# A change to a kernel

A Trainium2 kernel in raw Bass. Each change is traced through the code before it is run; then its result is given, and at the end why.

## The inputs

From the reference program:

~~~python
D_MODEL = 1024
BATCH = 1
SEQ = 1024
DEPTH = 2
N_MIXERS = 2
EPS = 1e-6
A_EXPAND = 2
A_WIDTH = A_EXPAND * D_MODEL
A_CHUNK = 128
A_HEADS = 16
A_HEAD_DIM = A_WIDTH // A_HEADS
B_GROUPS = ((128, 1), (512, 4), (2048, 16))
B_N_GROUPS = len(B_GROUPS)
B_HEADS = 16
B_HEAD_DIM = 64
B_WIDTH = B_HEADS * B_HEAD_DIM
B_QKV = B_N_GROUPS * 3 * B_WIDTH
B_TOTAL_HEADS = B_N_GROUPS * B_HEADS
REL_BUCKETS = 32
REL_EXACT = 8
REL_MAX_DISTANCE = 1024
N_A_LAYERS = (DEPTH + 1) // 2
N_B_LAYERS = DEPTH // 2
NEG_INF = -1e30
DEPTH_2 = 1
N_META = 16
CHUNK = 128
PAD = CHUNK - N_META
HEAD_DIM = 64
SB_HEADS = 4
SB_W = SB_HEADS * HEAD_DIM
SSD_HEADS = 8
SSD_W = SSD_HEADS * HEAD_DIM
SSD_GROUPS = 2
SSD_STATE = 128
SSD_CONV = 4
SSD_CONV_DIM = SSD_W + 2 * SSD_GROUPS * SSD_STATE
HG_HEADS = 4
HG_DK = 64
HG_DV = 64
HG_W = HG_HEADS * HG_DV
D_MIX = SB_W + SSD_W + HG_W
D_FF = 4 * D_MODEL
TINY = 1e-30
_first_inputs = second_inputs
_narrow_inputs = second_inputs
def setup_inputs(seed=0):
    out = dict(first_inputs(seed))
    for name, value in second_inputs(seed + 1).items():
        if name != "x":
            out[name + "_2"] = value
    return out
def setup_inputs(seed=0):
    import zlib
    import numpy as np
    out = dict(_drawn_inputs(seed))
    spreads = {}
    factors = {'ssd_D_2': 29.437}
    for name, (base, spread) in spreads.items():
        noise = np.random.default_rng([zlib.crc32(name.encode()), seed]).standard_normal(out[name].shape)
        drawn = base * np.exp(spread * noise) if base else spread * noise
        out[name] = jnp.asarray(drawn.astype(out[name].dtype))
    for name, factor in factors.items():
        out[name] = (out[name] * factor).astype(out[name].dtype)
    return out
~~~

## The kernel

This version passes the check below. Parts that the changes do not touch are left out, as marked.

~~~python
from contextlib import ExitStack
import numpy as np
import concourse.bass as bass
import concourse.mybir as mybir
F32 = mybir.dt.float32
F32R = mybir.dt.float32r
ACT = mybir.ActivationFunctionType
ALU = mybir.AluOpType
AX = mybir.AxisListType
P = 128
T = 1024
D = 1024
KT = D // P
EPS = 1e-6
HALF = 512
# ... lines 16 to 30 left out
    def sem(self, name):
        self.used.append(self.nc.alloc_semaphore(f"{self.name}_{name}"))
        return self.used[-1]
# ... lines 34 to 37 left out
def wait(eng, sem, value):
    if isinstance(value, int) and value <= 0:
        return
    eng.wait_ge(sem, value)
# ... lines 42 to 50 left out
        self.eng, self.sem, self.base, self.n = eng, sem, 0, 0
# ... lines 52 to 59 left out
class Stream:
    def __init__(self, st, buffers):
        self.nc, self.raw, self.hi, self.lo, self.uses, self.ran = st.nc, [], [], [], [], []
        self.loaded, self.hi_done, self.lo_done, self.multiplied = [], [], [], []
        for b in range(buffers):
            self.buffer(st, b)
    def buffer(self, st, b):
        self.raw.append(st.sb(f"w_raw{b}", [P, KT * P]))
        self.hi.append(st.sb(f"w_hi{b}", [P, KT * P], F32R))
        self.lo.append(st.sb(f"w_lo{b}", [P, KT * P], F32R))
        for sems, name in ((self.loaded, "loaded"), (self.hi_done, "hi_done"), (self.lo_done, "lo_done"), (self.multiplied, "multiplied")):
            sems.append(st.sem(f"w_{name}{b}"))
        self.uses.append(0)
        self.ran.append(0)
    def drop(self):
        for t in (self.raw, self.hi, self.lo, self.loaded, self.hi_done, self.lo_done, self.multiplied, self.uses, self.ran):
            t.pop()
    def passed(self, uses, ran):
        for b in range(len(self.raw)):
            self.uses[b] += uses[b]
            self.ran[b] += ran[b]
    def left(self, eng, b, n):
        wait(eng, self.multiplied[b], self.ran[b] + n)
    def load(self, sp, b, n, src, dst=None):
        n = self.uses[b] + n
        wait(sp, self.lo_done[b], n)
        sp.dma_start(self.raw[b][:, :] if dst is None else dst, src).then_inc(self.loaded[b], 16)
    def split_hi(self, act, b, n, free=None):
        act.wait_ge(self.loaded[b], 16 * (self.uses[b] + n) + 16)
        wait(act, *(free or (self.multiplied[b], self.ran[b] + n)))
        self.nc.scalar.activation(self.hi[b][:, :], self.raw[b][:, :], ACT.Copy).then_inc(self.hi_done[b], 1)
    def split_lo(self, dve, b, n):
        n = self.uses[b] + n
        dve.wait_ge(self.hi_done[b], n + 1)
        self.nc.vector.tensor_tensor(self.lo[b][:, :], self.raw[b][:, :], self.hi[b][:, :].bitcast(F32),
                                     ALU.subtract).then_inc(self.lo_done[b], 1)
    def split(self, pe, b, n):
        pe.wait_ge(self.lo_done[b], self.uses[b] + n + 1)
    def upper(self, pe, b, n):
        pe.wait_ge(self.hi_done[b], self.uses[b] + n + 1)
    def products(self, out, b, act_hi, act_lo, cols, ks=range(KT)):
        for k in ks:
            w = slice(k * P, k * P + P)
            for m, (wp, ap) in enumerate(((self.hi, act_hi), (self.lo, act_hi), (self.hi, act_lo))):
                last = self.nc.tensor.matmul(out, wp[b][:, w], ap[:, k, cols],
                                             start=(k == 0 and m == 0), stop=(k == KT - 1 and m == 2))
        return last
META = 16
U_SQ, U_SK = 8, 10
A_HEADS = 16
GROUPS = ((1, 1024), (4, 256), (16, 64))
WINDOW = 64
B_HEADS = 16
B_PAIRS = B_HEADS // 2
VEC = 384
BV = 3 * VEC
FAR = 1e30
REL_BUCKETS = 32
EXP_LN = "natural_log_exp_and_others"
SQRT_SET, GELU_SET = "sqrt_and_others", "gelu_apprx_tanh_and_others"
def over_same_bytes(nc, name, shape, dt=F32):
    with nc.sbuf_tensor(name, shape, dt) as t:
        return t
def block_tiles(nc, name, names):
    with Stage(nc, name) as st:
        return {n: tuple(st.sb(f"{n}_{part}", [P, KT // 2, HALF], F32R) for part in ("hi", "lo")) for n in names}
def half_tiles(nc, name):
    with Stage(nc, name) as st:
        return tuple(st.sb(part, [P, KT, HALF], F32R) for part in ("hi", "lo"))
def pair_tiles(nc):
    with Stage(nc, "ow") as st:
        st.sb("raw0", [P, KT * P])
        first = st.sb("first", [P, KT * P])
        spare = st.sb("spare", [P, HALF])
        st.sb("rest", [P, HALF])
        st.sb("raw1", [P, KT * P])
        second = st.sb("second", [P, KT * P])
        v = st.sb("v", [P, T])
        return first, second, spare, v
class Pairs:
    BLOCKS = ("a11", "s2", "s3", "a12", "s1", "a22", "s4")
    N = 7
    def __init__(self, st, slots, raws, spare):
        self.nc, self.raws, self.spare, self.slots = st.nc, raws, spare, slots
# ... lines 144 to 150 stand in the diff
        if name == "s1":
            return self.spare[:, :]
        return (second if name in ("s3", "a22") else first)[:, (HALF if name in ("a12", "a22", "s4") else 0):(KT * P if name in ("a12", "a22", "s4") else HALF)]
    def load(self, sp, j, one, two):
# ... lines 155 to 176 stand in the diff
            act.wait_ge(self.first_in[j % 2], 16 * (j // 2) + 16)
# ... lines 178 to 184 stand in the diff
        n = self.N * j + i
        dve.wait_ge(self.hi_done, n + 1)
        self.nc.vector.tensor_tensor(self.lo[n % self.slots][:, :], self.source(j, i), self.hi[n % self.slots][:, :].bitcast(F32),
                                     ALU.subtract).then_inc(self.lo_done, 1)
    def products(self, out, n, block, start, ks=range(KT // 2)):
        b = n % self.slots
        for k in ks:
            cols = slice(k * P, k * P + P)
            for m, (wp, ap) in enumerate(((self.hi, block[0]), (self.lo, block[0]), (self.hi, block[1]))):
                last = self.nc.tensor.matmul(out, wp[b][:, cols], ap[:, k, :], start=start and k == 0 and m == 0,
                                             stop=k == KT // 2 - 1 and m == 2, skip_group_check=True)
        return last
def gmlp(nc, a, w, hi, lo, x_kept, inv, vhat, y_dram, vecs, tiles, ident, ones, yo, norms, blocks, y_of, over_w):
    H = A_HEADS
    x = yo
    first_half, second_half = slice(0, HALF), slice(HALF, T)
    halves = (first_half, second_half)
    with Stage(nc, "ag") as st:
        with Stage(nc, "ae") as early:
            acc, squares = early.sb("acc", [P, T]), [early.sb(f"sq{b}", [P, T]) for b in range(2)]
        y_early = half_tiles(nc, "ye")
        blocks = dict(blocks)
        for name in ("b11", "t2"):
            blocks[name] = tuple(st.sb(f"{name}_{part}", [P, KT // 2, HALF], F32R) for part in ("hi", "lo"))
        with Stage(nc, "al") as late:
            gu, tg, th, sv = (late.sb(n, [P, T]) for n in ("gu", "tg", "th", "sv"))
            blocks["b22"] = tuple(late.sb(f"b22_{part}", [P, KT // 2, HALF], F32R) for part in ("hi", "lo"))
        with Stage(nc, "ao") as outs:
            sq = [outs.sb(f"sq{b}", [P, HALF]) for b in range(2)]
            scr = outs.sb("scr", [P, 3 * T])
            y_next = tuple(outs.sb(f"y_{part}", [P, KT, HALF], F32R) for part in ("hi", "lo"))
        vst = st.sb("vst", [P, 2, 4, KT, P])
        first, second, spare, v = over_w
        pairs = Pairs(st, 4, ((w.raw[0], w.raw[1]), (first, second)), spare)
        stats = st.sb("stats", [P, KT * 4, 6])
        n2, n3 = inv[:, first_half], inv[:, second_half]
        ws = ident
        bs = cbt = st.sb("bs", [P, P])
        gain = st.sb("gain", [P, KT])
        ln_g = st.sb("ln_g", [P, H])
        ln_b = st.sb("ln_b", [P, H])
        mv = st.sb("mv", [P, KT, 2])
        sd = st.sb("sd", [P, KT])
        rms_col = st.sb("rms_col", [P, KT])
        inv_col = st.sb("inv_col", [P, KT])
        rstd = st.sb("rstd", [P, KT])
        shift = st.sb("shift", [P, KT])
        eps = st.sb("eps", [P, 1])
        bank = [st.ps(f"bank{i}", [P, HALF]) for i in range(8)]
        bx, by, bz, bw = (b[:, :] for b in bank[0:4])
        z, sg, cs, total = bank[0:4], bank[4:6], bank[6], bank[7]
        s_x = st.sems("x_in", KT)
        s_norms = st.sem("norms_in")
        s_gain, s_eps, s_cst, s_lnp, s_hi, s_lo, s_sq, s_acc, s_tot, s_rms, s_icol, s_irow = (
            st.sem(n) for n in ("gain_in", "eps_s", "cst_in", "lnp_in", "hi_s", "lo_s", "sq_s", "acc_s", "tot_s", "rms_s", "icol_s", "irow_s"))
        s_bin_v, s_bmm, s_bv, s_bout, s_xin, s_ev, s_ysq, s_yacc, s_ytot, s_yln, s_inv = (
            st.sem(n) for n in ("bv_in", "bv_mm", "bv_s", "bv_out", "x_again", "y_out", "ysq_s", "yacc_s", "ytot_s", "yln_s", "inv_s"))
        s_vmm, s_gelu, s_bn, s_mv, s_sd, s_rstd, s_shift = (st.sem(n) for n in ("vmm", "gelu_s", "bn_s", "mv_s", "sd_s", "rstd_s", "shift_s"))
        s_vst = st.sems("v_stored", 2)
        s_vin, s_win, s_bin, s_vn, s_sg, s_cbt, s_th, s_th1, s_th2, s_s, s_y, s_yout = (
            st.sem(n) for n in ("v_in", "ws_in", "bs_in", "vn_s", "sg_s", "cbt_s", "th_s", "th1_s", "th2_s", "s_read", "y_s", "y_stored"))
        s_xn, s_sums, s_bhi, s_blo = (st.sem(n) for n in ("xn_s", "sums_s", "block_hi", "block_lo"))
        s_x11, s_n, s_c11, s_c12, s_c21, s_c22, s_gu = (st.sem(n) for n in ("x11_s", "n_s", "c11_s", "c12_s", "c21_s", "c22_s", "gu_s"))
        s_late, s_yhi, s_ylo = (st.sem(n) for n in ("late_in", "yhi_s", "ylo_s"))
        block = st.block()
        passes = [(0, (0, 1, 2, 3)), (0, (7, 4, 5, 6))] + [(f, tuple(range(KT))) for f in range(1, 4)]
        v_units = [(f, ms, kp, pi) for pi, (f, ms) in enumerate(passes) for kp in range(4)]
        NV = len(v_units)
        v_pairs = NV // 2
        order, count = {}, 0
        for f, ms in passes:
            for m in ms:
                count += 1
                order[f, m] = count
        outs = [(h, c) for h in range(2) for c in range(KT)]
        NO = len(outs)
        n_all = v_pairs + NO
        quarter = {"b11": (slice(0, 4), first_half), "t2": (slice(0, 4), first_half), "t4": (slice(0, 4), first_half),
                   "t3": (slice(0, 4), second_half), "t1": (slice(0, 4), second_half),
                   "b21": (slice(4, 8), first_half), "b22": (slice(4, 8), second_half)}
# ... lines 265 to 274 left out
        splits = [(0, k, 2) for k in range(0, H - 2, 2)] + [(0, H - 2, 1), (0, H - 1, 1)] + [(1, k, 2) for k in range(0, H, 2)]
# ... lines 276 to 284 left out
        def _(sp):
# ... lines 286 to 298 left out
            def load_pair(j):
                u = 24 * (j // KT) + 2 * (j % KT)
                pairs.load(sp, j, a["w_ug"][u], a["w_ug"][u + 1])
            def load_out(b, n):
                w.load(sp, b, v_pairs + n, a["w_ug"][24 * b + 16 + outs[n][1]])
# ... lines 304 to 317 left out
            for b in range(2):
                sp.wait_ge(w.lo_done[b], v_pairs)
            load_pair(0)
            for b in range(2):
                w.left(sp, b, v_pairs)
# ... lines 323 to 326 left out
            for j in range(H):
# ... lines 328 to 334 left out
                if j + 2 < H:
                    load_pair(j + 2)
            sp.wait_ge(pairs.lo_done, Pairs.N * (H - 1))
            for b in range(2):
                load_out(b, 0)
            for g in range(4):
                if g == 3:
                    sp.wait_ge(s_y, H)
                    sp.dma_start(y_dram[H - 1], th[:, second_half]).then_inc(s_yout, 16)
                sp.wait_ge(s_yout, 16 * (4 * g + 4))
                if g == 0:
                    sp.wait_ge(pairs.multiplied, Pairs.N * (H - 1) + 6)
# ... lines 347 to 361 left out
        def _(act):
# ... lines 363 to 370 left out
            def geluses(pi):
# ... lines 372 to 375 left out
                for m in ms:
                    if m == ms[-1]:
                        w.left(act, 1, 2 * pi + 2)
# ... lines 379 to 402 left out
            for u in range(3, NV):
# ... lines 404 to 419 left out
                if u == NV - 1:
                    for i in range(3):
                        pairs.split_hi(act, 0, i)
# ... lines 423 to 430 left out
            def value(j):
                act.wait_ge(pairs.multiplied, Pairs.N * j + 4)
# ... lines 433 to 436 left out
            def first_product(j):
                act.wait_ge(pairs.multiplied, Pairs.N * j + 1)
# ... lines 439 to 448 left out
            def y_upper(n):
                (y_hi, y_lo), raw = y_split(n)
                h, k, ne = splits[n]
                if h == 0:
                    act.wait_ge(s_y, k + ne)
                    act.wait_ge(pairs.multiplied, Pairs.N * (H - 1) + (2 if k < KT else 4))
                else:
                    act.wait_ge(s_late, 16 * (k // 4) + 16)
                    if k < KT:
                        act.wait_ge(pairs.multiplied, Pairs.N * H)
                    else:
                        w.left(act, 0, v_pairs + KT)
                nc.scalar.activation(y_hi, raw, ACT.Copy).then_inc(s_yhi, 1)
            w.left(act, 1, v_pairs)
            block_hi("t3")
            for j in range(H):
                last = j == H - 1
                pairs.split_hi(act, j, 3)
# ... lines 467 to 477 left out
                pairs.split_hi(act, j, 4)
# ... lines 479 to 482 left out
                pairs.split_hi(act, j, 5)
# ... lines 484 to 489 left out
                pairs.split_hi(act, j, 6)
# ... lines 491 to 496 left out
                if not last:
                    for i in range(3):
                        pairs.split_hi(act, j + 1, i)
                else:
                    for n in range(4, 7):
                        y_upper(n)
                    act.wait_ge(pairs.lo_done, Pairs.N * H)
                    for b in range(2):
                        w.split_hi(act, b, v_pairs)
                    y_upper(7)
            value_late(H - 1)
            gate(H - 1)
# ... lines 509 to 515 left out
            for n, (h, c) in enumerate(outs):
                w.split_hi(act, 0, v_pairs + n + 1)
# ... lines 518 to 522 left out
                w.split_hi(act, 1, v_pairs + n + 1)
# ... lines 524 to 533 left out
        def _(pe):
            for u, (f, ms, kp, pi) in enumerate(v_units):
# ... lines 536 to 566 left out
                last.then_inc(w.multiplied[b], 1)
# ... lines 568 to 587 left out
            for j in range(H):
                for i, (name, out, start) in enumerate(PRODUCTS):
                    n = Pairs.N * j + i
                    pe.wait_ge(pairs.lo_done, n + 1)
# ... lines 592 to 603 left out
                    if j == 0:
                        if start:
                            pe.wait_ge(s_gelu, order[3, {0: 0, 1: 1, 2: 2, 4: 3}[i]])
                        for c in range(2):
                            pe.wait_ge(s_blo, 2 * made.index(name) + c + 1)
                            last = pairs.products(out, n, blocks[name], start, range(2 * c, 2 * c + 2))
                    else:
                        last = pairs.products(out, n, blocks[name], start)
                    last.then_inc(pairs.multiplied, 1)
                gating(j)
            def out(n, b, ks):
                h, c = outs[n]
                for k in ks:
# ... lines 617 to 619 left out
                    for m, (wp, yp) in enumerate(((w.hi, y_hi), (w.lo, y_hi), (w.hi, y_lo))):
                        last = nc.tensor.matmul(z[n % 4][:, :], wp[b][:, ws_], yp[:, at, :], start=(k == 0 and m == 0), stop=(k == H - 1 and m == 2),
                                                skip_group_check=True)
                if ks[-1] in (KT - 1, H - 1):
                    last.then_inc(w.multiplied[b], 1)
# ... lines 625 to 629 left out
            lower, upper = tuple(range(KT)), tuple(range(KT, H))
            for n in range(NO):
                if n < 4:
                    pe.wait_ge((s_c11, s_n, s_c21, s_c12)[n], (H, 2 * H, H, H)[n])
                else:
                    pe.wait_ge(s_ysq, n - 3)
                w.split(pe, 0, v_pairs + n)
                out(n, 0, lower)
                if n == 1:
                    out(0, 1, upper[-1:])
                w.split(pe, 1, v_pairs + n)
                out(n, 1, upper[:-1] if n == 0 else upper)
                if n == 3:
                    pe.wait_ge(s_bin_v, 48)
                    pe.wait_ge(s_s, 2 * H)
                    pe.wait_ge(s_cbt, H)
                    for gr in range(3):
                        nc.tensor.matmul(bank[4 + gr][0:B_HEADS, 0:VEC], table[:, gr * B_HEADS:(gr + 1) * B_HEADS],
                                         hot[:, gr * VEC:(gr + 1) * VEC], start=True, stop=True).then_inc(s_bmm, 1)
                if n == KT:
                    sums(0)
            sums(1)
        @block.vector
        def _(dve):
            nc.vector.memset(eps[:, :], EPS).then_inc(s_eps, 1)
            dve.wait_ge(s_gain, 16)
            def part(k):
                dve.wait_ge(s_hi, k + 1)
                nc.vector.scalar_tensor_tensor(lo[:, k, :], x[:, k, :], gain[:, k:k + 1], hi[:, k, :].bitcast(F32),
                                               ALU.mult, ALU.subtract).then_inc(s_lo, 1)
            def add(k):
                dve.wait_ge(s_sq, k + 1)
                if k == 1:
                    nc.vector.tensor_tensor(acc[:, :], squares[0][:, :], squares[1][:, :], ALU.add).then_inc(s_acc, 1)
                else:
                    dve.wait_ge(s_acc, k - 1)
                    nc.vector.tensor_tensor(acc[:, :], acc[:, :], squares[k % 2][:, :], ALU.add).then_inc(s_acc, 1)
            def statistics(pi):
                f, ms = passes[pi]
                for m in ms:
                    dve.wait_ge(s_gelu, order[f, m])
                    nc.vector.bn_stats(stats[:, 4 * m + f, :], vst[:, f % 2, :, m, :]).then_inc(s_bn, 1)
            def norm(k):
                dve.wait_ge(s_irow, 1)
                nc.vector.scalar_tensor_tensor(x[:, k, :], x[:, k, :], gain[:, k:k + 1], inv[:, :], ALU.mult, ALU.mult).then_inc(s_xn, 1)
            def block_lo(name):
                for c in range(2):
                    dve.wait_ge(s_bhi, 2 * made.index(name) + c + 1)
                    nc.vector.tensor_tensor(blocks[name][1][:, 2 * c:2 * c + 2, :], part_of(name, c),
                                            blocks[name][0][:, 2 * c:2 * c + 2, :].bitcast(F32), ALU.subtract).then_inc(s_blo, 1)
            def combine(name, one, two, op):
                for c in range(2):
                    nc.vector.tensor_tensor(part_of(name, c), part_of(one, c), part_of(two, c), op).then_inc(s_sums, 1)
            w.split_lo(dve, 0, 0)
            part(0)
            part(1)
            w.split_lo(dve, 1, 0)
            add(1)
            for k in range(2, KT):
                part(k)
                if k == 5:
                    w.split_lo(dve, 0, 1)
                add(k)
            w.split_lo(dve, 1, 1)
            for u in range(3, NV):
                if u + 1 < NV:
                    w.split_lo(dve, (u + 1) % 2, (u + 1) // 2)
                if u == 3:
                    dve.wait_ge(s_rms, 1)
                    nc.vector.reciprocal(inv_col[:, :], rms_col[:, :]).then_inc(s_icol, 1)
                if u == 8:
                    dve.wait_ge(s_rms, 3)
                    nc.vector.reciprocal(inv[:, :], inv[:, :]).then_inc(s_irow, 1)
                if 9 <= u < 13:
                    for k in range(2):
                        norm(2 * (u - 9) + k)
                if u == 13:
                    dve.wait_ge(s_xn, KT)
                    combine("t3", "b22", "t3", ALU.subtract)
                if u == 14:
                    block_lo("b11")
                    dve.wait_ge(s_sums, 2)
                    dve.wait_ge(s_blo, 2)
                    combine("t2", "b11", "t3", ALU.add)
                if u == 16:
# ... lines 715 to 722 stand in the diff
                    pairs.split_lo(dve, 0, 2)
                if u % 4 == 3:
                    statistics(v_units[u][3])
            block_lo("t3")
            dve.wait_ge(s_bn, 8 * 4)
            for m in range(KT):
                last = nc.vector.bn_aggr(mv[:, m, :], stats[:, 4 * m:4 * m + 4, :])
            last.then_inc(s_mv, 1)
            dve.wait_ge(s_lnp, 32)
            def done(n):
                dve.wait_ge(pairs.multiplied, n)
            def gates(j):
                dve.wait_ge(s_sg, j + 1)
                dve.wait_ge(s_bin, 16 * j + 16)
                nc.vector.scalar_tensor_tensor(cbt[:, :], cs[:, 0:P], ln_b[:, j:j + 1], bs[:, :], ALU.mult, ALU.add).then_inc(s_cbt, 1)
                dve.wait_ge(s_cbt, j + 1)
                for h in range(2):
                    nc.vector.scalar_tensor_tensor(
                        sv[:, halves[h]].rearrange("p (m d) -> p m d", d=P),
                        sg[h][:, :].rearrange("p (m d) -> p m d", d=P), ln_g[:, j:j + 1],
                        cbt[:, :].rearrange("p (a d) -> p a d", a=1).broadcast_to([P, 4, P]), ALU.mult, ALU.add).then_inc(s_s, 1)
            def difference(j):
                done(Pairs.N * j + 2)
                dve.wait_ge(s_x11, j + 1)
                nc.vector.tensor_tensor(n2, n2, by, ALU.subtract).then_inc(s_n, 1)
            def last_value(j):
                done(Pairs.N * j + 7)
                nc.vector.tensor_tensor(gu[:, second_half], bw, n2, ALU.add).then_inc(s_c12, 1)
            def swish(j):
                dve.wait_ge(s_th, j + 1)
                nc.vector.scalar_tensor_tensor(th[:, :], th[:, :], 1.0, tg[:, :], ALU.add, ALU.mult).then_inc(s_th1, 1)
            def times_value(j):
                dve.wait_ge(s_th1, j + 1)
                dve.wait_ge(s_c11, j + 1)
                dve.wait_ge(s_gu, j + 1)
                nc.vector.scalar_tensor_tensor(th[:, :], th[:, :], -0.5, gu[:, :], ALU.mult, ALU.mult).then_inc(s_th2, 1)
            def result(j):
                dve.wait_ge(s_th2, j + 1)
                dve.wait_ge(s_s, 2 * j + 2)
                nc.vector.tensor_tensor(y_of["raw"][:, j, :], th[:, first_half], sv[:, first_half], ALU.mult)
                nc.vector.tensor_tensor(th[:, second_half], th[:, second_half], sv[:, second_half], ALU.mult).then_inc(s_y, 1)
            def y_lower(n):
                (y_hi, y_lo), raw = y_split(n)
                dve.wait_ge(s_yhi, n + 1)
                nc.vector.tensor_tensor(y_lo, raw, y_hi.bitcast(F32), ALU.subtract).then_inc(s_ylo, 1)
            for j in range(H):
                last = j == H - 1
                if j:
                    last_value(j - 1)
                pairs.split_lo(dve, j, 3)
                pairs.add_four(dve, j)
                if j == 0:
                    block_lo("b21")
                    difference(j)
                    dve.wait_ge(s_sums, 4)
                    dve.wait_ge(s_blo, 6)
                    combine("t1", "t2", "b22", ALU.subtract)
                    block_lo("t1")
                    dve.wait_ge(s_sums, 6)
                    combine("t4", "t2", "b21", ALU.subtract)
                pairs.split_lo(dve, j, 4)
                if j:
                    gates(j - 1)
                    difference(j)
                else:
                    dve.wait_ge(s_sd, 1)
                    nc.vector.reciprocal(rstd[:, :], sd[:, :]).then_inc(s_rstd, 1)
                    dve.wait_ge(s_rstd, 1)
                    nc.vector.scalar_tensor_tensor(shift[:, :], mv[:, :, 0:1].rearrange("p m a -> p (m a)"), -1.0,
                                                   rstd[:, :], ALU.mult, ALU.mult).then_inc(s_shift, 1)
                    block_lo("t4")
                pairs.split_lo(dve, j, 5)
                if j:
                    swish(j - 1)
                done(Pairs.N * j + 3)
                dve.wait_ge(s_n, 2 * j + 1)
                nc.vector.tensor_tensor(n3, bz, n2, ALU.add).then_inc(s_n, 1)
# ... lines 800 to 811 stand in the diff
                    for n in range(4):
                        y_lower(n)
                done(Pairs.N * j + 5)
                dve.wait_ge(s_n, 2 * j + 2)
                nc.vector.tensor_tensor(tg[:, second_half], bw, n3, ALU.add).then_inc(s_c22, 1)
                if not last:
                    pairs.split_lo(dve, j + 1, 1)
                if j:
                    result(j - 1)
                done(Pairs.N * j + 6)
                nc.vector.tensor_tensor(tg[:, first_half], bz, n2, ALU.add).then_inc(s_c21, 1)
                if not last:
                    pairs.split_lo(dve, j + 1, 2)
            for n in range(4, 7):
                y_lower(n)
            w.split_lo(dve, 0, v_pairs)
            last_value(H - 1)
            dve.wait_ge(s_sg, H)
            w.split_lo(dve, 1, v_pairs)
            y_lower(7)
            gates(H - 1)
            swish(H - 1)
            times_value(H - 1)
            result(H - 1)
            y_lower(8)
            for n, (h, c) in enumerate(outs):
                w.left(dve, 0, v_pairs + n + 1)
                w.split_lo(dve, 0, v_pairs + n + 1)
                if n in (2, 3, 4, 5):
                    y_lower(9 + n - 2)
                if n == KT - 1:
                    for i in range(4):
                        y_lower(13 + i)
                if n == 4:
                    dve.wait_ge(s_bin_v, 48)
                    for gr in range(3):
                        dve.wait_ge(s_bmm, gr + 1)
                        cols = slice(gr * VEC, (gr + 1) * VEC)
                        nc.vector.scalar_tensor_tensor(far[:, cols], bank[4 + gr][0:B_HEADS, 0:VEC], -1.0, far[:, cols],
                                                       ALU.mult, ALU.add).then_inc(s_bv, 1)
                w.left(dve, 1, v_pairs + n + 1)
                w.split_lo(dve, 1, v_pairs + n + 1)
                if 0 < c < KT - 1:
                    dve.wait_ge(s_ysq, KT * h + c + 1)
                    if c == 1:
                        nc.vector.tensor_tensor(inv[:, halves[h]], sq[0][:, :], sq[1][:, :], ALU.add).then_inc(s_yacc, 1)
                    else:
                        dve.wait_ge(s_yacc, (KT - 2) * h + c - 1)
# ... lines 860 to 865 stand in the diff
            pool.dma_start(table, a["rel_bias"]).then_inc(s_bin_v, 16)
            pool.wait_ge(s_bv, 3)
            for gr in range(3):
                pool.dma_start(vecs[gr * B_HEADS:(gr + 1) * B_HEADS, :], far[:, gr * VEC:(gr + 1) * VEC]).then_inc(s_bout, 16)
            pool.wait_ge(s_bout, 48)
            for gr in range(3):
                for h in range(0, B_HEADS, 4):
                    pool.dma_start(tiles[gr * B_HEADS + h:gr * B_HEADS + h + 4, :, :],
                                   bass.AP(vecs.tensor, (gr * B_HEADS + h) * VEC + P - 1, [[VEC, 4], [-1, P], [1, 2 * P]])).then_inc(s_bout, 16)
            pool.wait_ge(s_bout, 48 + 16 * 12)
    w.passed((n_all, n_all), (n_all, n_all))
BIAS_TILES, BIAS_WIDTH = (3, 2, 1), (256, 256, 128)
def attention_tiles(nc):
    with Stage(nc, "at") as st:
        q = st.sb("q", [P, T])
        k_ = st.sb("k", [P, T + 2 * WINDOW])
        v = st.sb("v", [P, T // P + 1, P])
        bias = [[[st.sb(f"bias{g}{h}{x}", [P, BIAS_WIDTH[g]]) for x in range(BIAS_TILES[g])] for h in range(2)] for g in range(3)]
        logit = [st.sb(f"logit{b}", [P, 2, 256]) for b in range(2)]
        p = [st.sb(f"p{b}", [P, 2, 256]) for b in range(2)]
        return q, k_, v, bias, logit, p
def dilated_attention(nc, a_in, w, hi, lo, x_kept, yo, over_yo, inv, inv_post, x_out, bias_dram, o_dram, lse_dram, lead, lead_sum, ident, ones, post, pre):
    turns = 3 * B_PAIRS
    tiles = T // P
    SUB = 12
    with Stage(nc, "da") as st:
        nvar, width = BIAS_TILES, BIAS_WIDTH
        q, k_, v, bias, logit, p = over_yo
        q_new = st.sb("q_new", [P, T])
        k_new = st.sb("k_new", [P, T])
        v_new = st.sb("v_new", [P, T + 2 * WINDOW])
        pt = [st.sb("pt0", [P, 512])]
        y = x_again = over_same_bytes(nc, "da_y", [P, KT, T])
        m = [st.sb(f"m{b}", [P, T]) for b in range(2)]
        sq = [st.sb(f"sq{b}", [P, T]) for b in range(2)]
        acc = st.sb("acc", [P, T])
        st.sb("y_rest", [P, 3 * T])
        raws = over_same_bytes(nc, "da_raws", [P, 3, T])
        w.buffer(st, 2)
        pt.append(st.sb("pt1", [P, 512]))
        st.sb("spare", [P, 2 * KT])
        eps = st.sb("eps", [P, 1])
        nmax = st.sb("nmax", [P, tiles, B_HEADS])
        pad = st.sb("pad", [P, 1])
        pair_max = st.sb("pair_max", [P, tiles, 2])
        den = st.sb("den", [P, 3, tiles, B_HEADS])
        o = st.sb("o", [P, tiles, P])
        before = st.sb("before", [P, tiles, P])
        rden = st.sb("rden", [P, tiles, 2])
        lse_old = st.sb("lse_old", [P, tiles, B_HEADS])
        lse_new = st.sb("lse_new", [P, tiles, B_HEADS])
        lnd = st.sb("lnd", [P, tiles, 2])
        top = st.sb("top", [P, tiles, 2])
        both = st.sb("both", [P, 2, tiles, 2])
        share = st.sb("share", [P, 2, tiles, 2])
        wsum = st.sb("wsum", [P, tiles, 2])
        lns = st.sb("lns", [P, tiles, 2])
        rsum = st.sb("rsum", [P, tiles, 2])
        gain = st.sb("gain", [P, KT])
        post2 = st.sb("post2", [P, KT])
        meta = st.sb("meta", [P, KT, META])
        msq = st.sb("msq", [P, KT, META])
        th = [q_new, k_new]
        ym, xsq, xacc = [t[:, 0:HALF] for t in th], [t[:, HALF:] for t in th], pt[0]
        ysq = [v_new[:, b * HALF:(b + 1) * HALF] for b in range(2)]
        yacc = o[:, :, :].rearrange("p m c -> p (m c)")
        z = [st.ps(f"z{h}", [P, HALF]) for h in range(2)]
        qk = [st.ps(f"qk{b}", [P, HALF]) for b in range(2)]
        tr = [st.ps(f"tr{b}", [P, HALF]) for b in range(2)]
        pv = [st.ps(f"pv{b}", [P, HALF]) for b in range(2)]
        s_piece, s_new = st.sems("piece", 2), st.sem("new")
        (s_qs, s_vt, s_vts, s_qk, s_max, s_exp, s_t, s_pt, s_pv, s_rden, s_o, s_keep, s_bias, s_odma, s_zero, s_l, s_ldma) = (
            st.sem(x) for x in ("qs", "vt", "vts", "qk_s", "max", "exp", "t", "pt_s", "pv_s", "rden_s", "o_s", "keep", "bias_s", "odma", "zero", "l", "ldma"))
        s_free, s_ident, s_eps, s_m, s_xp, s_hi, s_lo, s_sq, s_acc, s_tot, s_ln, s_inv, s_kept = (
            st.sem(x) for x in ("gate_read", "ident_in", "eps_s", "m_s", "xp", "hi_s", "lo_s", "sq_s", "acc_s", "tot_s", "ln_s", "inv_s", "kept"))
        s_lnd, s_share, s_lns, s_merge, s_before, s_stored, s_turned, s_yt = (
            st.sem(x) for x in ("lnd_s", "share_s", "lns_s", "merge", "before_in", "stored", "turned", "yt"))
        s_raw, s_th, s_gate, s_lse, s_y, s_hi2, s_lo2 = (st.sem(x) for x in ("gate_raw", "th_s", "gate_s", "lse_s", "y_s", "hi2_s", "lo2_s"))
        s_ym, s_yx, s_yhi, s_xsq, s_xacc, s_xtot, s_xln = (st.sem(x) for x in ("ym", "yx", "yhi", "xsq", "xacc", "xtot", "xln"))
        s_x, s_meta, s_mg, s_mhi, s_msq, s_ev, s_ysq, s_yacc, s_ytot, s_yln, s_ydone = (
            st.sem(x) for x in ("x_again", "meta_in", "meta_s", "meta_hi", "meta_sq", "y_out", "ysq_s", "yacc_s", "ytot_s", "yln_s", "ydone"))
        block = st.block()
        first = (qk, tr, pv)
        units = range(3, 24)
        use = lambda j: (j % 2, turns + j // 2)
        done = lambda eng, j: eng.wait_ge(w.multiplied[j % 2], w.ran[j % 2] + (j - 1) // 2)
# ... lines 952 to 1070 left out
        def _(act):
# ... lines 1072 to 1155 left out
            def split(j):
                if j == 4:
                    w.split_hi(act, *use(j), free=(s_piece[1], 3 * turns + 3))
                else:
                    w.split_hi(act, *use(j), free=(w.multiplied[j % 2], w.ran[j % 2] + (j - 3) // 2))
# ... lines 1161 to 1204 left out
        def _(pe):
# ... lines 1206 to 1325 left out
            for j in units:
                b = j % 2
                w.split(pe, *use(j))
                if j < 8:
# ... lines 1330 to 1336 left out
                    last.then_inc(w.multiplied[b], 1)
                elif j == 8:
                    w.split(pe, *use(9))
                    for k in range(KT):
                        pe.wait_ge(s_lo2, k + 1)
                        for b in range(2):
                            last = w.products(out_bank[b][:, :], b, hi, lo, halves[0], (k,))
                            if k == KT - 1:
                                last.then_inc(w.multiplied[b], 1)
                elif j > 9:
# ... lines 1347 to 1349 left out
                    w.products(out_bank[j % 4][:, :], b, hi, lo, halves[out_of(j)[0]]).then_inc(w.multiplied[b], 1)
# ... lines 1351 to 1621 left out
SB_HEADS, HD = 4, 64
# ... lines 1623 to 1627 left out
class Ssd:
    PHASES = 7
    LEAD_PHASES = (0, 2, 4)
    def __init__(self, st, proj, conv, o_cat, keep, tile, bank, cst, first, count):
        self.nc, self.proj, self.conv, self.o_cat, self.first, self.count = st.nc, proj, conv, o_cat, first, count
# ... lines 1633 to 1637 left out
        (self.s_xbc, self.s_zf, self.s_abc, self.s_cb, self.s_bc, self.s_ab, self.s_seg, self.s_rl, self.s_es, self.s_xt, self.s_x, self.s_xw,
         self.s_zt, self.s_m, self.s_yo, self.s_st, self.s_state, self.s_yd, self.s_z, self.s_sq, self.s_ln, self.s_rms, self.s_out,
         self.s_left, self.s_chain) = (
            st.sem(f"sd_{n}") for n in ("xbc", "zf", "abc", "cb", "bc", "ab", "seg", "rl", "es", "xt", "x", "xw", "zt", "m",
                "yo", "st", "state", "yd", "z", "sq", "ln", "rms", "out", "left", "chain"))
# ... lines 1643 to 1649 left out
        first = i < self.lead
# ... lines 1651 to 1815 left out
def projection_and_sticks(nc, a, w, hi, lo, inv, x, x_again, x_out, over_x, heads, hg, keep, table, cst, proj, conv, o_cat, ident, ones):
# ... lines 1817 to 1829 left out
    NS = len(steps)
    N = NS * SB_HEADS
# ... lines 1832 to 1835 left out
    in_slot = lambda c: range(first_slot + rest * c // N, first_slot + rest * (c + 1) // N) if 0 <= c < N else ()
    tok = lambda kt: (0, META) if kt == 0 else (META + (kt - 1) * P, P)
    neg_tri, neg_ones, neg, blocks = (cst[n] for n in ("neg_suffix", "neg_ones", "not_before", "block64"))
    with Stage(nc, "pr") as st:
# ... lines 1840 to 1893 left out
        summed = lambda c: len([x_ for x_ in range(c) if steps[x_ % NS][1] > 0])
        def drive(eng, piece, slot, phase):
            for p in range(6, first_slot):
                piece(p)
            for c in range(-1, N):
                slot(c)
            for k in range(n_phases):
                if k < 6:
                    slot(N + k)
# ... lines 1903 to 1908 left out
        def _(sp):
# ... lines 1910 to 1937 left out
            def piece(p):
# ... lines 1939 to 1942 left out
                if j == 1:
# ... lines 1944 to 1947 left out
                    if u == HI:
                        sp.wait_ge(s_zout, 48)
                        sp.wait_ge(s_pv, N)
# ... lines 1951 to 1998 left out
        def _(act):
# ... lines 2000 to 2058 left out
            def slot(c):
                if c + 1 < N:
# ... lines 2061 to 2070 left out
                if 0 <= c < N:
# ... lines 2072 to 2119 left out
        def _(pe):
# ... lines 2121 to 2184 left out
            def slot(c):
                if c + 1 < N:
# ... lines 2187 to 2200 left out
                if 0 <= c < N:
# ... lines 2202 to 2205 left out
                    wait(pe, s_acc, summed(c))
# ... lines 2207 to 2211 left out
                if 1 <= c <= N:
# ... lines 2213 to 2215 left out
            def phase(k):
                if k >= n_phases:
                    return
                if k == 0:
                    pe.wait_ge(s_w, N)
# ... lines 2221 to 2225 left out
        def _(dve):
# ... lines 2227 to 2356 left out
            def slot(c):
                if 0 <= c < N:
# ... lines 2359 to 2361 left out
                    if kt:
                        wait(dve, s_acc, summed(c))
# ... lines 2364 to 2368 left out
                if c + 1 < N:
# ... lines 2370 to 2374 left out
                    wait(dve, s_acc, summed(c))
# ... lines 2376 to 2466 left out
def gated_recurrence(nc, proj, gain, cst, keep, count, rows, x, x_in, o_cat, hg, one):
    NL = LEVELS + 1
    with Stage(nc, "hg") as st:
# ... lines 2470 to 2483 left out
        add = st.sb("add", [P, 2, P])
# ... lines 2485 to 2496 left out
        (s_par, s_mag, s_em, s_soft, s_logf, s_lk, s_key, s_cum, s_ecum, s_end, s_kend, s_qe, s_dist, s_ed, s_dqk, s_tr, s_tm,
         s_sc, s_masked, s_op, s_sp, s_state, s_o, s_ss, s_ln, s_rr, s_gt, s_out, s_left, s_c, s_o2, s_used, s_co) = (
            st.sem(v) for v in ("par", "mag_s", "em", "soft_s", "logf_s", "lk", "key_s", "cum_s", "ecum_s", "end", "kend_s", "qe_s",
                                "dist_s", "ed", "dqk", "tr", "tm_s", "sc_s", "masked_s", "op", "sp", "state_s", "o_s", "ss_s", "ln_s",
                                "rr_s", "gt", "out", "left", "chain", "o2", "used", "chain_o"))
# ... lines 2502 to 2730 left out
class Hgrn:
    PHASES = 8
    def __init__(self, st, proj, o_cat, keep, tile, bank, cst, first, count):
        self.nc, self.proj, self.o_cat, self.first, self.count = st.nc, proj, o_cat, first, count
        self.k, self.t, self.cst = keep, tile, cst
        self.sc, self.pT, self.pO, self.pS, self.pG = bank
        (self.s_raw, self.s_mag, self.s_em, self.s_soft, self.s_lk, self.s_cum, self.s_key, self.s_ecum, self.s_end, self.s_dist, self.s_ed,
         self.s_kend, self.s_qe, self.s_dqk, self.s_tr, self.s_tm, self.s_gt, self.s_sc, self.s_masked, self.s_prob, self.s_used, self.s_sp,
         self.s_state, self.s_op, self.s_o, self.s_ss, self.s_ln, self.s_rr, self.s_out, self.s_left, self.s_chain) = (
            st.sem(f"hg_{n}") for n in ("raw", "mag", "em", "soft", "lk", "cum", "key", "ecum", "end", "dist", "ed", "kend",
                "qe", "dqk", "tr", "tm", "gt", "sc", "masked", "prob", "used", "sp", "state", "op", "o", "ss", "ln", "rr", "out", "left", "chain"))
# ... lines 2742 to 2903 left out
            link(nc.vector.tensor_tensor(t["add"], self.pS.rearrange("p (h t) -> p h t", h=2),
                                         self.cst["block64"].rearrange("p (a t) -> p a t", a=1).broadcast_to([P, 2, P]), ALU.mult))
# ... lines 2906 to 2917 left out
def output_and_mlp(nc, a, w, hi, lo, hi_f, lo_f, inv, x, proj, conv, o_cat, keep, cst, first, out):
    tiles, quarters, pairs = T // P, 4, KT // 2
# ... lines 2920 to 2927 left out
    second = at["out", 1, 0, 0]
# ... lines 2929 to 2931 left out
    assert n_ssd + n_hg + 2 <= second - 4
    with Stage(nc, "om") as st:
# ... lines 2934 to 3000 left out
        def _(act):
# ... lines 3002 to 3020 left out
            def scale(h, cs):
                w.left(act, 1, (last_out[h] + 1) // 2)
# ... lines 3023 to 3028 left out
            for n, u in enumerate(units):
# ... lines 3030 to 3032 left out
                if second - 4 <= n < second:
                    for g in range(2):
                        upper(tiles + 2 * (n - second + 4) + g)
# ... lines 3036 to 3049 left out
        def _(pe):
# ... lines 3051 to 3060 left out
            for n, u in enumerate(units):
# ... lines 3062 to 3064 left out
                if second - 4 <= n < second:
                    for g in range(2):
                        transposes(tiles + 2 * (n - second + 4) + g)
# ... lines 3068 to 3088 left out
                last.then_inc(w.multiplied[b], 1)
# ... lines 3090 to 3094 left out
        def _(dve):
# ... lines 3096 to 3124 left out
            for n, u in enumerate(units):
# ... lines 3126 to 3133 left out
                if second - 4 <= n < second:
                    for g in range(2):
                        lower(tiles + 2 * (n - second + 4) + g)
                w.left(dve, b, n // 2 + 1)
# ... lines 3138 to 3298 left out
~~~

## The check

Each version is built for the chip and then run in the instruction-level simulator with its race detector on. The run must end, and the outputs must be finite and agree with the reference within bounds. A version can fail by a data race, a semaphore race, a deadlock, NaN or inf, wrong values, a read of memory that it has not written, or a refusal by the build. The simulator fills memory that was never written with NaN and refuses most reads of bytes that still belong to an earlier tile.

## Change 1, to the kernel above

~~~diff
--- before.py
+++ after.py
@@ -144,7 +144,8 @@
         self.hi = [st.sb(f"p_hi{i}", [P, HALF], F32R) for i in range(slots)]
         self.lo = [st.sb(f"p_lo{i}", [P, HALF], F32R) for i in range(slots)]
         self.first_in, self.second_in = st.sems("p_first", 2), st.sems("p_second", 2)
-        self.summed, self.hi_done, self.lo_done, self.multiplied = (st.sem(f"p_{n}") for n in ("summed", "hi_done", "lo_done", "multiplied"))
+        self.early_sums, self.late_sums, self.hi_done, self.lo_done, self.multiplied = (
+            st.sem(f"p_{n}") for n in ("early_sums", "late_sums", "hi_done", "lo_done", "multiplied"))
     def source(self, j, i):
         first, second = self.raws[j % 2]
         name = self.BLOCKS[i]
@@ -155,22 +156,24 @@
         wait(sp, self.lo_done, self.N * (j - 1))
         sp.dma_start(self.raws[j % 2][0][:, :], one).then_inc(self.first_in[j % 2], 16)
         sp.dma_start(self.raws[j % 2][1][:, :], two).then_inc(self.second_in[j % 2], 16)
-    def add_second(self, dve, j):
+    def add_second(self, pool, j):
         first, second = self.raws[j % 2]
-        dve.wait_ge(self.second_in[j % 2], 16 * (j // 2) + 16)
-        self.nc.vector.tensor_tensor(self.spare[:, :], second[:, 0:HALF], second[:, HALF:], ALU.add).then_inc(self.summed, 1)
-    def add_lower(self, dve, j):
+        pool.wait_ge(self.second_in[j % 2], 16 * (j // 2) + 16)
+        wait(pool, self.lo_done, self.N * (j - 1) + 5)
+        wait(pool, self.late_sums, 2 * j - 1)
+        self.nc.gpsimd.tensor_tensor(self.spare[:, :], second[:, 0:HALF], second[:, HALF:], ALU.add).then_inc(self.early_sums, 1)
+    def add_lower(self, pool, j):
         first, second = self.raws[j % 2]
-        dve.wait_ge(self.first_in[j % 2], 16 * (j // 2) + 16)
-        self.nc.vector.tensor_tensor(second[:, 0:HALF], second[:, 0:HALF], first[:, 0:HALF], ALU.add).then_inc(self.summed, 1)
+        pool.wait_ge(self.first_in[j % 2], 16 * (j // 2) + 16)
+        self.nc.gpsimd.tensor_tensor(second[:, 0:HALF], second[:, 0:HALF], first[:, 0:HALF], ALU.add).then_inc(self.early_sums, 1)
     def add_three(self, dve, j):
         first, second = self.raws[j % 2]
-        dve.wait_ge(self.summed, 4 * j + 1)
-        self.nc.vector.tensor_tensor(first[:, 0:HALF], first[:, 0:HALF], self.spare[:, :], ALU.add).then_inc(self.summed, 1)
+        dve.wait_ge(self.early_sums, 2 * j + 2)
+        self.nc.vector.tensor_tensor(first[:, 0:HALF], first[:, 0:HALF], self.spare[:, :], ALU.add).then_inc(self.late_sums, 1)
     def add_four(self, dve, j):
         first, second = self.raws[j % 2]
-        dve.wait_ge(self.summed, 4 * j + 3)
-        self.nc.vector.tensor_tensor(first[:, HALF:], first[:, HALF:], first[:, 0:HALF], ALU.add).then_inc(self.summed, 1)
+        dve.wait_ge(self.late_sums, 2 * j + 1)
+        self.nc.vector.tensor_tensor(first[:, HALF:], first[:, HALF:], first[:, 0:HALF], ALU.add).then_inc(self.late_sums, 1)
     def split_hi(self, act, j, i):
         n, name = self.N * j + i, self.BLOCKS[i]
         if name in ("a11", "a12"):
@@ -178,7 +181,8 @@
         elif name == "a22":
             act.wait_ge(self.second_in[j % 2], 16 * (j // 2) + 16)
         else:
-            act.wait_ge(self.summed, 4 * j + {"s1": 1, "s3": 2, "s2": 3, "s4": 4}[name])
+            act.wait_ge(*{"s1": (self.early_sums, 2 * j + 1), "s3": (self.early_sums, 2 * j + 2),
+                          "s2": (self.late_sums, 2 * j + 1), "s4": (self.late_sums, 2 * j + 2)}[name])
         wait(act, self.multiplied, n - self.slots + 1)
         self.nc.scalar.activation(self.hi[n % self.slots][:, :], self.source(j, i), ACT.Copy).then_inc(self.hi_done, 1)
     def split_lo(self, dve, j, i):
@@ -715,8 +719,6 @@
                     block_lo("t2")
                 if u == NV - 1:
                     w.left(dve, 0, v_pairs)
-                    pairs.add_second(dve, 0)
-                    pairs.add_lower(dve, 0)
                     pairs.split_lo(dve, 0, 0)
                     pairs.add_three(dve, 0)
                     pairs.split_lo(dve, 0, 1)
@@ -800,12 +802,9 @@
                 if j == 0:
                     block_lo("b22")
                 pairs.split_lo(dve, j, 6)
-                if not last:
-                    pairs.add_second(dve, j + 1)
                 if j:
                     times_value(j - 1)
                 if not last:
-                    pairs.add_lower(dve, j + 1)
                     pairs.split_lo(dve, j + 1, 0)
                     pairs.add_three(dve, j + 1)
                 else:
@@ -860,6 +859,9 @@
                         nc.vector.tensor_tensor(inv[:, halves[h]], inv[:, halves[h]], sq[c % 2][:, :], ALU.add).then_inc(s_yacc, 1)
         @block.gpsimd
         def _(pool):
+            for j in range(H):
+                pairs.add_second(pool, j)
+                pairs.add_lower(pool, j)
             pool.wait_ge(s_yout, 16 * H)
             pool.dma_start(hot, a["hot"]).then_inc(s_bin_v, 16)
             pool.dma_start(far, a["far"]).then_inc(s_bin_v, 16)
~~~

### Trace

1. The diff, in order.
- `Pairs.__init__`: semaphore `summed` becomes `early_sums` and `late_sums`.
- `add_second`: moves from `nc.vector` to `nc.gpsimd`, writes `spare`, reads both halves of `second`, and gains waits on `lo_done` and `late_sums`.
- `add_lower`: moves to `nc.gpsimd`; reads `first[:, 0:HALF]` and updates `second[:, 0:HALF]`.
- `add_three`, `add_four`: stay on Vector, with renumbered waits and increments on `late_sums`.
- `split_hi`: the waits for s1, s3, s2 and s4 are renumbered.
- Vector at `u == NV - 1`: the calls `add_second(dve, 0)` and `add_lower(dve, 0)` go.
- Vector in the `j` loop: the same calls for `j + 1` go.
- Pool block: a loop over `j` in `range(H)` issues both adds ahead of `pool.wait_ge(s_yout, 16 * H)`.

2. Semaphore counts. Pool raises `early_sums` twice per pair: s1 at 2j+1, s3 at 2j+2. Vector raises `late_sums` twice: s2 at 2j+1, s4 at 2j+2. For j=0 the `split_hi` waits are 1, 2, 1, 2; for j=7 they are 15, 16, 15, 16; for j=15 they are 31, 32, 31, 32. Each semaphore has one incrementing engine in order, so the counts name the intended sums.

3. Is `second[:, 0:HALF]` safe between the two Pool adds? `add_second` reads it and `add_lower` then writes it. Both cover 128 partitions, and the Trainium skill's GPSIMD page says core k serves partitions 16k..16k+15 of every instruction and takes the next only after finishing its share. No core touches another's partitions, and `add_lower` does not read `spare`. By that page this likely closes; it does not say how the race detector judges the pair.

4. Legality: fp32 SBUF operands of [128, 512], two inputs, an add. Pool supports `tensor_tensor`, and no PSUM operand appears.

5. Is `first[:, 0:HALF]` overwritten by `add_three` while Pool reads it? `dve.wait_ge(self.early_sums, 2 * j + 2)` requires `add_lower(j)` complete. The a11 reads are issued earlier too: `split_lo(…, 0)` precedes `add_three` on Vector and itself waits for `hi_done`, which covers Scalar's read. Likely closed.

6. Reuse of `spare` between pairs. Its readers for pair j-1 are s1 (index 4) on Scalar and Vector, and `add_three(j-1)`. Pool waits `lo_done >= 7(j-1)+5`, the s1 lower split, which follows its upper split. It also waits `late_sums >= 2j-1`, which is `add_three(j-1)`. For j=1 the values are 5 and 1; for j=8, 54 and 15; for j=15, 103 and 29. Later reuse holds. For j=0 they are -2 and -1, and `wait` returns without waiting.

7. So which access of the bytes of `spare` precedes pair 0? `first, second, spare, v = over_w`, and `pair_tiles` lays out raw0 (1024 columns), first (1024), spare (512), rest (512), raw1 (1024), second (1024), v (1024). `Stream.buffer` lays out raw, hi, lo of 1024 columns each: w_raw0, w_hi0, w_lo0, w_raw1, w_hi1, w_lo1. Matching the two, `first` lies on `w.hi[0]`, `spare` on the first half of `w.lo[0]`, `second` on `w.hi[1]`, and `v` on `w.lo[1]`. The stage addresses are in left-out lines, but the name `over_w` and the raw0/raw1 placeholders fit this. So does the remaining `w.left(dve, 0, v_pairs)`: before the change the other Vector destinations there for pair 0 were `w.raw[0]`, `w.raw[1]` and `p_lo` tiles, so `spare` was the destination that this wait on stream buffer 0 protected.

8. What orders Pool's first write after the matmuls that read `w.lo[0]`? There are 5 passes of 4 units, so NV=20 and `v_pairs`=10. Unit 18 is the last on buffer 0 and unit 19 the last on buffer 1. Before the change, Vector ran `w.left(dve, 0, 10)`, meaning unit 18 multiplied, and then `add_second(dve, 0)`. That wait stays on Vector; the moved instruction is now on Pool, whose queue has only `pool.wait_ge(self.second_in[0], 16)` in force.

9. Could `second_in[0]` carry that order through SP? SP runs `sp.wait_ge(w.lo_done[b], v_pairs)` for both buffers and then `load_pair(0)`. Only after that load does it run `w.left(sp, b, v_pairs)`. For j=0 `load` adds no wait. `lo_done[0] >= 10` says the lower split of unit 18 was written, which happens before its matmuls read it. `lo_done[1] >= 10` says the lower split of unit 19 was made. Vector issues that at u=18; it needs `hi_done[1] >= 10`, whose `split_hi` needs `multiplied[1] >= 9`, completion of unit 17. Unit 18 comes later on the PE, so its completion is not implied.

10. Other routes: the printed Vector code at u=18 before that split waits for nothing of unit 18. Lines 304 to 317 on SP are left out, but a wait there on the last multiplications would make the printed `w.left(sp, b, v_pairs)` after `load_pair(0)` redundant; its placement shows that loading the raws is meant to start while the matmuls still run. No printed line closes the gap.

11. Can the accesses meet in time? Unit 18 may begin about when the split of unit 19 finishes. The two loads are 512 KiB each, a few microseconds by the DMA page. Unit 18 reads `w.lo[0]` over many matmuls. Pool can write fp32 sums into `w.lo[0]` while PE loads weights from it. Even without overlap in simulated time, no semaphore relates the write to those reads.

12. Remaining places. Later pairs load `first` and `second` after SP's `w.left` for both buffers. SP's `load(j)` waits `lo_done >= 7(j-1)`, which covers all splits and sums of pair j-2, so Pool's reads of those raws are over. For deadlock: Pool at j needs its own two loads and splits and sums of j-1, and none of those needs `early_sums` of j. No cycle appears.

13. Weighing: counters, later reuse, engine legality and progress hold. The fault is the first `add_second` on Pool, which lost the protection of `w.left(dve, 0, v_pairs)` over bytes shared with `w.lo[0]`. Corrupted weights could follow as wrong values, but the unordered write against the PE reads would be reported first. The forecast is a data race on SBUF.

Verdict before the run: it fails with a data race (chance of passing: 5 in 100).

### Result

The version read memory that it had not written, or went out of bounds.

~~~text
RuntimeError: Attempt to read data for sbuf tensor all_w_lo0 (id: 34) accessed memory that's potentially conflicting with
  - ow_spare (line 28, 
~~~

## Trying a fix

Step 8 found it: tensor `all_w_lo0` (id 34) is `w.lo[0]`; `ow_spare` (line 28, then cut) is `spare`. Pool needs `multiplied[0]` at 10 before `add_second(pool, 0)`; one wait ahead of its loop supplies that. Later pairs are covered, as step 12 holds.

~~~diff
--- before.py
+++ after.py
@@ -860,4 +860,5 @@
         @block.gpsimd
         def _(pool):
+            w.left(pool, 0, v_pairs)
             for j in range(H):
                 pairs.add_second(pool, j)
~~~

`w.left(pool, 0, v_pairs)` puts Pool's first write of `spare` after the last matmuls that read `w.lo[0]`. Those matmuls need nothing from Pool, so no cycle arises. The next increments of `multiplied[0]` come in the output products, after all pair splits and thus after this wait. The printed waits also cover pair reuse. What remains is a second fault hidden by the first, perhaps in left-out lines. Chance of passing: 90 in 100.

The patched version passed the check.

The run confirms that the one wait on Pool is enough for this check; the patched version was not run on a chip. It cures the order and leaves both sums on Pool. Pool's first sum can no longer overlap unit 18, as Vector's could not before. By the printed code, moving SP's `w.left` for buffer 0 ahead of `load_pair(0)` would also order the two, since Pool waits for that load; this was not run.

## Why change 1 failed

Before the change, Vector's queue order put `w.left(dve, 0, v_pairs)` ahead of the first sum; on Pool no wait ordered that sum after unit 18. The check reported the missing order by its own rule: most reads of bytes that another tile has taken are refused. A chip could be harmed: engines are ordered only by semaphores, as the Trainium skill's architecture page says, so matmuls could load sums as weights. No chip run shows it.

The trace in hindsight. The cause was reached in steps 7 to 11; the class in step 13 was wrong. It said "the unordered write against the PE reads would be reported first" without comparing the check's two rules. Step 7 had already found that one address carries two tensors, and the check "refuses most reads of bytes that still belong to an earlier tile". Once Pool's write takes the bytes for `spare`, a remaining read under the old name meets that refusal. Step 11 left the timing open with "can write", so it never asked under which name the late read would be made.

Step 10 inferred the unprinted SP lines from where `w.left(sp, b, v_pairs)` stands; that was plausible support, not proof. Steps 8 and 9, which decide the order, hold on a recount.

To carry over. When an instruction moves to another engine, list the waits that stood before it on the old queue, and check that the waits on the new queue, directly or through other engines, still order it after every earlier access of the bytes it writes and every earlier write of the bytes it reads. Count accesses made under another tensor's name where bytes are overlaid. If the two tensors have different names, this simulator may refuse the late read instead of reporting a race.
